# A change to a kernel

A Trainium2 kernel in Tile. Each change is traced through the code before it is run; then its result is given, and at the end why.

## The inputs

From the reference program:

~~~python
D_MODEL = 1024
BATCH = 1
SEQ = 1024
DEPTH = 1
N_M = 4
HD_M = 128
MW = N_M * HD_M
MLSTM_CHUNK = 128
CONV_W = 5
N_A = 4
HD_A = 64
AW = N_A * 2 * HD_A
D_MIX = MW + AW
Q_BLOCK = 128
REL_BUCKETS = 32
REL_MAX_DIST = 128
D_FF = 4 * D_MODEL
EPS = 1e-6
C_QK_M = 0
C_V_M = 2 * MW
C_O_M = 3 * MW
C_G = 4 * MW
C_Q_A = C_G + 4 * N_M
C_K_A = C_Q_A + AW
C_V_A = C_K_A + AW
D_IN = C_V_A + AW
kernel_name = 'hybrid_mlstm_diffattn_block'
_drawn_inputs = setup_inputs
def setup_inputs(seed: int = 0) -> dict:
    key = jax.random.key(seed)
    ks = jax.random.split(key, 20)
    f32 = jnp.float32
    nrm = lambda k, s, sc: jax.random.normal(k, s, f32) * sc
    forget_base = jnp.array([0.0, 1.0, 0.0, 1.0], f32)[:, None] * jnp.linspace(3.0, 6.0, N_M, dtype=f32)[None, :]
    return {
        'x': nrm(ks[0], (BATCH, SEQ, D_MODEL), 1.0),
        'norm1_g': 1.0 + nrm(ks[1], (DEPTH, D_MODEL), 0.02),
        'w_in': nrm(ks[2], (DEPTH, D_MODEL, D_IN), D_MODEL ** -0.5),
        'conv_w': nrm(ks[3], (DEPTH, CONV_W, 2 * MW), CONV_W ** -0.5),
        'conv_b': nrm(ks[4], (DEPTH, 2 * MW), 0.01),
        'gate_b': forget_base[None] + nrm(ks[5], (DEPTH, 4, N_M), 0.1),
        'mlstm_norm_g': 1.0 + nrm(ks[6], (DEPTH, MW), 0.02),
        'q_norm_g': 1.0 + nrm(ks[7], (DEPTH, HD_A), 0.02),
        'k_norm_g': 1.0 + nrm(ks[8], (DEPTH, HD_A), 0.02),
        'lambdas': nrm(ks[9], (DEPTH, 4, HD_A), 0.1),
        'diff_norm_g': 1.0 + nrm(ks[10], (DEPTH, AW), 0.02),
        'rel_bias': nrm(ks[11], (REL_BUCKETS, N_A), 0.5),
        'w_out': nrm(ks[12], (DEPTH, D_MIX, D_MODEL), D_MIX ** -0.5),
        'norm2_g': 1.0 + nrm(ks[13], (DEPTH, D_MODEL), 0.02),
        'w_ff1': nrm(ks[14], (DEPTH, D_MODEL, D_FF), D_MODEL ** -0.5),
        'w_ff2': nrm(ks[15], (DEPTH, D_FF, D_MODEL), D_FF ** -0.5),
    }
def setup_inputs(seed=0):
    import zlib
    import numpy as np
    out = dict(_drawn_inputs(seed))
    spreads = {}
    factors = {'conv_b': 8.0,
     'mlstm_norm_g': 7.942,
     'q_norm_g': 5.437,
     'k_norm_g': 5.831,
     'lambdas': 5.165,
     'diff_norm_g': 5.466,
     'norm2_g': 3.322}
    for name, (base, spread) in spreads.items():
        noise = np.random.default_rng([zlib.crc32(name.encode()), seed]).standard_normal(out[name].shape)
        drawn = base * np.exp(spread * noise) if base else spread * noise
        out[name] = __import__('jax').numpy.asarray(drawn.astype(out[name].dtype))
    for name, factor in factors.items():
        out[name] = (out[name] * factor).astype(out[name].dtype)
    return out
~~~

## The kernel

This version passes the check below. Parts that the changes do not touch are left out, as marked.

~~~python
import heapq
import math
from contextlib import ExitStack, nullcontext
import concourse.bass as bass
import concourse.tile as tile
from concourse import mybir
from concourse._compat import with_exitstack
from concourse.masks import make_identity
F32 = mybir.dt.float32
F32R = mybir.dt.float32r
AF = mybir.ActivationFunctionType
ALU = mybir.AluOpType
PSUM = bass.MemoryType.PSUM
P = 128
# ... lines 15 to 19 left out
HB = 512
# ... lines 21 to 47 left out
        before = [set() for _ in jobs]
        after = [set() for _ in jobs]
# ... lines 50 to 76 left out
        latest, at, t = [None] * n, {}, 4.9
# ... lines 78 to 121 left out
def hybrid_block_kernel(ctx: ExitStack, tc: tile.TileContext, xT, xR, w_v, w_k, w_c, w_va, w_qg, w_o, w_1, w_2, w_2q, vec, rel, outT):
# ... lines 123 to 223 left out
    for name, slots, ctx2 in (("wpool2", (0, 1), w2ctx), ("wpool3", (2, 3, 4), wctx)):
# ... lines 225 to 258 left out
    with tc.tile_pool(reuse_waits="tile", name="ps0", bufs=1, space=PSUM) as ps0:
# ... lines 260 to 280 left out
        stp.tile([P, 32], F32, name="above")
# ... lines 282 to 328 left out
        def split(dst, x, at, name, g=None, both=True):
# ... lines 330 to 356 left out
        def wsplit2(name, slots, j, x, at, first=False):
# ... lines 358 to 365 left out
        def product(to, a, an, name, slots, start, stop, first=False):
# ... lines 367 to 532 left out
        for i, slot in enumerate((0, 1, 2, 4)):
# ... lines 534 to 616 left out
    def when(t, f, *args):
        heapq.heappush(table, (t + moved.get(len(made), 0.0), len(made), f, args))
        made.append(t)
# ... lines 620 to 749 left out
        for (rows, _), at in zip(dirs, (P - 1, 0)):
# ... lines 751 to 791 left out
        for (rows, _), at in zip(dirs, (P - 1, 0)):
# ... lines 793 to 902 left out
    def g_room(h):
        raw = wraw.tile([P, 1056], F32, tag="raw", name=f"raw_o{h}", bufs=2)
# ... lines 905 to 1112 left out
        for j, k, some in turn:
# ... lines 1114 to 1161 left out
    for tag, bufs in (("pl", 2), ("pav", 1), ("pw", 1)):
# ... lines 1163 to 1223 left out
        it.ats[j2] = at = tpool.tile([P, HB], F32, tag="at", name=f"at{it.qb}{it.h}{j2}", bufs=4)
# ... lines 1225 to 1233 left out
        it.on = tpool.tile([P, P], F32, tag="on", name=f"on{it.qb}{it.h}", bufs=6)
# ... lines 1235 to 1284 left out
    def split_ahead(tiles, src, lo_eng, t, pre, floor=-99.0):
# ... lines 1286 to 1302 left out
            T = gate_w[h] if h < 2 else split_ahead(lambda h=h: w_tiles(f"o{h}"), w_c[8 + h], nc.gpsimd, w_at[h], "P")
# ... lines 1304 to 1336 left out
    def swap():
        nonlocal ypool, yq, y, cctx, opool
# ... lines 1339 to 1341 left out
        ypool = ctx.enter_context(tc.tile_pool(reuse_waits="tile", name="ypool", bufs=1))
        yq = [[ypool.tile([P, 2, HB], F32, tag=f"y0_{j}", name=f"y0_{j}") for j in range(KT // 2)]]
        y = [[yq[0][n // 2][:, n % 2] for n in range(KT)]]
        cctx = ExitStack()
        opool = cctx.enter_context(tc.tile_pool(reuse_waits="tile", name="opool", bufs=1))
        mix[1][NH:] = [opool.tile([P, 2, HB], F32R, name=f"mix1{NH + h}") for h in range(NH)]
        load_mix(0)
    ypool = yq = y = cctx = opool = None
# ... lines 1350 to 1422 left out
    def h_part(V, n, first, end):
        if first == 0:
            V[0] = psum1(n)
        k_order = (4, 5, 6, 0, 1, 2, 3, 7)
        hi, lo, _ = V["w"][0]
        for j in range(first, end):
            k = k_order[j]
            kt = slice(k * P, (k + 1) * P)
            mm3(V[0], hi[:, kt], lo[:, kt], mix[1][k][:, 0], mix[1][k][:, 1], j == 0, j == KT - 1)
    def h_room(n):
        nc.sync.dma_start(y[1][n], xT[n][:, HB:])
    def h_add(V, n):
        nc.vector.tensor_tensor(y[1][n], V[0], y[1][n], op=ALU.add)
    def h_square(V, n):
        if n == 0:
            acc[1] = opool.tile([P, HB], F32, tag="yacc1", name="yacc1")
        V["sq"] = acc[1] if n == 0 else opool.tile([P, HB], F32, tag="ysq", name=f"ysq1{n}", bufs=1)
        nc.scalar.activation(V["sq"], y[1][n], AF.Square)
        nc.scalar.dma_start(y_dram[1][n], y[1][n])
    def h_sum(V, n):
        if n > 0:
            nc.vector.tensor_tensor(acc[1], acc[1], V["sq"], op=ALU.add)
    def psum1(n):
        if n < 2:
            return psB.tile([P, HB], F32, tag=("pw", "pa")[n], name=f"pw1{n}", bufs=n + 1)
        return psF.tile([P, HB], F32, tag=f"q{4 + n % 4}", name=f"pw1{n}")
    when(A["LM"], load_mix, 1)
    u = A["HS"]
    parts_at = {0: ((0, 0, 7), (3.5, 7, 8)), 1: ((1.75, 0, 4), (2.75, 4, 7), (3.75, 7, 8))}
    ends = {0: 3.75, 1: 4.0}
    for n in range(2, KT):
        parts_at[n] = ((2 * n, 0, 4), (2 * n + 1, 4, 8))
        ends[n] = 2 * n + 2.0
    def room_at(n):
        return A["HF"] + u * ends[n - 3] + 0.01 if n > 2 else -99.0
    for n in range(KT):
        t = A["HF"] + u * parts_at[n][0][0]
        V = {"w": split_ahead(lambda n=n: w_out(n, 1), w_o[n], nc.vector, t, "H", room_at(n))}
        for p, first, end in parts_at[n]:
            when(A["HF"] + u * p, h_part, V, n, first, end)
        t = A["HF"] + u * ends[n]
        when(max(t + A["HX"], A["S2"] + 0.02), h_room, n)
        when(t + A["HE"], h_add, V, n)
        if 1 <= n < 7:
            f, *args = coarse_sums("a6")[n - 1]
            push((t + A["HE"] + 0.005, 10**6 + 200 + len(table), add_with, (n, f, *args)))
        when(t + A["HQ"], h_square, V, n)
        when(t + A["HA"], h_sum, V, n)
    def run(until):
        while table and table[0][0] < until:
            _, _, f, args = heapq.heappop(table)
            f(*args)
    run(A["S2"])
    tpool.tile([P, 88], F32, name="above")
    bctx.close()
    mctx2, fctx = ExitStack(), ExitStack()
    mpool2 = mctx2.enter_context(tc.tile_pool(reuse_waits="tile", name="mpool2", bufs=1, side="right"))
    y1pool = mctx2.enter_context(tc.tile_pool(reuse_waits="tile", name="y1pool", bufs=1, side="right"))
    xctx = ExitStack()
    xpool = xctx.enter_context(tc.tile_pool(reuse_waits="tile", name="xpool", bufs=1, side="right"))
    yq.append([y1pool.tile([P, 2, HB], F32, tag=f"y1_{j}", name=f"y1_{j}") for j in range(KT // 2)])
    y.append([yq[1][n // 2][:, n % 2] for n in range(KT)])
    def parts(pool, name, shape, tag=None, bufs=1):
        return [pool.tile(shape, F32R, tag=f"{tag or name}{x}", name=f"{name}{x}", bufs=bufs) for x in "hl"]
    def cut_hi(dst, src, idx=slice(None)):
        nc.scalar.activation(dst[0][idx], src, AF.Copy)
    def cut_lo(dst, src, idx=slice(None)):
        nc.vector.tensor_tensor(dst[1][idx], src, dst[0][idx].bitcast(F32), op=ALU.subtract)
    def cut(*args):
        cut_hi(*args)
        cut_lo(*args)
    xf = {i: parts(xpool, f"x{i}", [P, 4, HB]) for i in (1, 2)}
    wa = [parts(mpool2, f"wa{i}", [P, 2, HB]) for i in range(2)]
    wb, we = (parts(mpool2, n, [P, 2, HB]) for n in ("wb", "we"))
    wd = [parts(mpool2, f"wd{i}", [P, HB]) for i in range(2)]
    raw_e, raw_o = {}, {}
    def load_e(c, again=False):
        raw_e[c] = mpool2.tile([P, 2, HB], F32, tag="re", name=f"re{c}{'b' if again else ''}", bufs=2)
        nc.sync.dma_start(raw_e[c].rearrange("p a b -> p (a b)"), w_1[2 * c])
    def load_o(c):
# ... lines 1503 to 1509 stand in the diff
    def normed(l, j):
        for n in (2 * j, 2 * j + 1):
            g = minus_g2 if l == 1 and n < 4 else g2
            nc.vector.scalar_tensor_tensor(y[l][n], y[l][n], g[:, n : n + 1], r2[l], op0=ALU.mult, op1=ALU.mult)
    def block(k, l):
        return [yq[l][2 * k], yq[l][2 * k + 1]]
    def x_part(i, src, j):
        return xf[i], src[j], (slice(None), slice(2 * j, 2 * j + 2))
    psctx.close()
    psF = ctx.enter_context(tc.tile_pool(reuse_waits="tile", name="psF", bufs=1, space=PSUM))
    norms = row_norms(0)
    when(A["N0"], next, norms)
    when(A["N1"], next, norms, None)
    for j in range(4):
        t = A["XN"] + j * A["XD"]
        when(t, normed, 0, j)
        when(t + A["XH"], lambda a: cut_hi(*a), x_part(1 + j // 2, block(j // 2, 0), j % 2))
        when(t + A["XL"], lambda a: cut_lo(*a), x_part(1 + j // 2, block(j // 2, 0), j % 2))
        t = A["WN"] + j * A["WD"]
        when(A["RE"] if j < 2 else t - 2 * A["WD"] + A["WL"] + 0.01, load_e, j)
        when(t, lambda c: cut_hi(w_a(c), raw_e[c]), j)
        when(t + A["WL"], lambda c: cut_lo(w_a(c), raw_e[c]), j)
    run(1e9)
    order.close()
    cctx.close()
    x2pool = fctx.enter_context(tc.tile_pool(reuse_waits="tile", name="x2pool", bufs=1))
    xf |= {i: parts(x2pool, f"x{i}", [P, 4, HB]) for i in (3, 6, 5, 7, 4)}
    order = ctx.enter_context(ExitStack())
# ... lines 1538 to 1545 stand in the diff
        table.append((t + moved.get(len(table), 0.0), len(table), f, args))
    bank = {}
    def product(p, wf, wi, i, start, stop):
        for k in range(4):
            kt = slice(k * P, (k + 1) * P)
            wh, wl = (x[wi][:, kt] for x in wf)
            xh, xl = (x[:, k] for x in xf[i])
            go = start and k == 0
            nc.tensor.matmul(p, wh, xh, start=go, stop=False, skip_group_check=True)
            nc.tensor.matmul(p, wh, xl, start=False, stop=False, skip_group_check=True)
            nc.tensor.matmul(p, wl, xh, start=False, stop=stop and k == 3, skip_group_check=True)
    def psum(c, x):
        q = 4 * (c % 2) + x
        if x == 0 and c < N_FIRST:
            q = (0, 1, 4, 5, 6, 7)[c]
        bank[c, x] = psF.tile([P, HB], F32, tag=f"q{q}", name=f"m{c}_{x}")
        return bank[c, x]
    at = lambda i: (slice(None), i)
    ops = {
        1: lambda c: product(psum(c, 0), w_a(c), at(0), 1, True, True),
        2: lambda c: product(bank[c, 0], w_a(c), at(1), 2, False, True),
        6: lambda c: product(psum(c, 1), wb, at(0), 6, True, True),
        5: lambda c: product(psum(c, 2), we, at(1), 5, True, True),
        7: lambda c: product(psum(c, 3), we, at(0), 7, True, True),
        3: lambda c: product(bank[c, 2], wb, at(1), 3, False, True),
        4: lambda c: product(bank[c, 3], wd[c % 2], at(slice(None)), 4, False, True),
    }
    ends_at, begin = {}, {}
    for c in range(N_FIRST):
        when(max(2 * c - 1, 0), ops[1], c)
        ends_at[1, c] = max(2 * c, 1)
        t = min(2 * c + 2, 2 * N_FIRST - 1)
        when(t, ops[2], c)
        ends_at[2, c] = t + 1
    t = 2 * N_FIRST
    for c in range(N_PAIR):
        begin[c] = t
        last = (1, 6, 2, 5, 7, 3, 4)
        for i in (6, 5, 7, 3, 4) if c < N_FIRST else last if c == N_PAIR - 1 else (1, 6, 5, 7, 2, 3, 4):
            when(t, ops[i], c)
            t += 1
            ends_at[i, c] = t
    begin[N_PAIR] = T2 = t
    t1, tv, tw, sq1, sq2, gs1, gs2 = {}, {}, {}, {}, {}, {}, {}
    sub, add = ALU.subtract, ALU.add
    def mlp_tile(tag, c, bufs=1):
        return mpool2.tile([P, HB], F32, tag=tag, name=f"{tag}_{c}", bufs=bufs)
    def store(i, c, src, eng=nc.sync):
        eng.dma_start(g_dram[i - 1][c // 2][c % 2], src)
    def relu2(t, src=None, to=None):
        nc.scalar.activation(t, t if src is None else src, AF.Relu)
        nc.scalar.activation(t, t, AF.Square)
        if to is not None:
            store(*to, t, nc.scalar)
    def keep1(c):
        t1[c] = mlp_tile("x1", c, 2)
        nc.scalar.activation(t1[c], bank[c, 0], AF.Copy)
    def first_sq1(c):
        sq1[c] = mlp_tile("w" if c in (3, 5) else "v", f"s{c}")[:, None]
        relu2(sq1[c][:, 0], bank[c, 0], (1, c))
    def new_sq1(c):
        sq1[c] = y1pool.tile([P, 2, HB], F32, tag="y1_0", name=f"sq1_{c}")
    def s11(c):
        new_sq1(c)
        relu2(sq1[c][:, 0], bank[c, 0], (1, c))
    def again_x1(c):
        t1[c] = mlp_tile("x1", f"b{c}", 2)
        nc.sync.dma_start(t1[c], x_dram[c])
    def again_s11(c):
        new_sq1(c)
        nc.sync.dma_start(sq1[c][:, 0], g_dram[0][c // 2][c % 2])
    def make_v(c):
        tv[c] = mlp_tile("v", c)
        nc.vector.tensor_tensor(tv[c], bank[c, 1], t1[c], op=sub)
    def make_w(c):
        tw[c] = mlp_tile("w", c)
        nc.vector.tensor_tensor(tw[c], tv[c], bank[c, 2], op=sub)
    def c22(c):
        pool, tag = (ypool, "y0_1") if c in (1, 3, 5) else (y1pool, "y1_1")
        sq2[c] = pool.tile([P, 2, HB], F32, tag=tag, name=f"sq2_{c}")
        nc.vector.tensor_tensor(sq2[c][:, 1], tw[c], bank[c, 3], op=sub)
    def c12(c):
        nc.vector.tensor_tensor(sq1[c][:, 1], bank[c, 2], tv[c], op=sub)
# ... lines 1629 to 1635 stand in the diff
        gs2[c] = y1pool.tile([P, 2, HB], F32, tag="y1_3", name=f"gs2_{c}")
        nc.vector.tensor_tensor(gs2[c][:, 0], sq2[c][:, 1], gs1[c][:, 1], op=add)
    def sums3(c):
        nc.vector.tensor_tensor(gs2[c][:, 1], gs2[c][:, 0], sq2[c][:, 0], op=sub)
    for c in range(N_PAIR):
        e = {i: ends_at[i, c] + 0.01 for i in ops}
        when(e[1], keep1, c)
        if c < N_FIRST:
            when(e[1] + 0.6, lambda c: nc.sync.dma_start(x_dram[c], t1[c]), c)
            when(e[2], first_sq1, c)
            when(begin[c] - (0.6 if c > 0 else 2), again_x1, c)
            when(begin[c] + 1.2, again_s11, c)
        else:
            when(e[2], s11, c)
        when(e[6], make_v, c)
        when(e[5], make_w, c)
        when(e[7], c22, c)
        when(e[7] + 0.3, lambda c: relu2(sq2[c][:, 1], to=(3, c)), c)
        d = c == N_PAIR - 1
        late = 1.35 if d else 0
        when(e[3] + late, c12, c)
        when(e[3] + 0.3 + late, lambda c: relu2(sq1[c][:, 1]), c)
        when(e[4] + late, c21, c)
        when(e[4] + 0.3 + late, lambda c: relu2(sq2[c][:, 0], to=(2, c)), c)
        when(e[4] + (7.5 if d else 0.28), sums1, c)
        when(e[4] + (10.5 if d else 0.8), sums2, c)
        when(e[4] + (14 if d else 1.3 if c + 1 < N_FIRST else 1.4), sums3, c)
        for d, i, f in ((0.9, 7, lambda c: gs1[c][:, 0]), (0.95, 5, lambda c: gs1[c][:, 1]),
                        (1.3, 6, lambda c: gs2[c][:, 0]), (1.9, 4, lambda c: gs2[c][:, 1])):
            when(e[4] + d + (10 if c == N_PAIR - 1 and i == 6 else 14 if c == N_PAIR - 1 else 0), lambda c, i, f: store(i, c, f(c)), c, i, f)
    def sum_s(c):
        nc.vector.tensor_tensor(raw_o[c][:, 1], raw_o[c][:, 0], raw_o[c][:, 1], op=add)
    def sum_7(c):
        nc.vector.tensor_tensor(raw_o[c][:, 0], raw_o[c][:, 0], raw_e[c][:, 0], op=add)
    def sum_u(c):
        nc.vector.tensor_tensor(raw_e[c][:, 0], raw_e[c][:, 0], raw_o[c][:, 1], op=add)
    def sum_3(c):
        nc.vector.tensor_tensor(raw_e[c][:, 1], raw_e[c][:, 1], raw_e[c][:, 0], op=add)
    parts_of = {
        "a": lambda c: (w_a(c), raw_e[c]),
        "d": lambda c: (wd[c % 2], raw_o[c][:, 1]),
        "u": lambda c: (wb, raw_e[c][:, 0], at(0)),
        "3": lambda c: (wb, raw_e[c][:, 1], at(1)),
        "e": lambda c: (we, raw_o[c]),
    }
    def when_cut(hi, lo, x, c):
        when(hi, lambda: cut_hi(*parts_of[x](c)))
        when(lo, lambda: cut_lo(*parts_of[x](c)))
    def when_sum(t, f, c):
        when(t, f, c)
    for n in range(1, N_PAIR):
        b = begin[n - 1]
        if n == 1:
            when_cut(b + 2.2, b + 2.5, "d", n)
            when(b + 2.5, sum_s, n)
            when(b + 2.6, sum_7, n)
            when(b + 3.1, sum_u, n)
            when_cut(b + 3.45, b + 4.3, "u", n)
            when(b + 4.4, sum_3, n)
            when_cut(b + 3.8, b + 5.35, "e", n)
            when_cut(b + 5.4, b + 5.9, "3", n)
        elif n <= N_FIRST:
            when_cut(b + 0.9, b + 1.55, "d", n)
            when(b + 1.6, sum_s, n)
            when(b + 2.3, sum_7, n)
            when(b + 2.31, sum_u, n)
            when_cut(b + 2.55, b + 2.8, "u", n)
            when(b + 3.3, sum_3, n)
            when_cut(b + 2.9, b + 3.55, "e", n)
            when_cut(b + 4.02, b + 4.25, "3", n)
        else:
            when_cut(b + 2.5, b + 3.3, "d", n)
            when(b + 3.35, sum_s, n)
            when(b + 4.3, sum_7, n)
            when(b + 4.35, sum_u, n)
            when(b + 4.4, sum_3, n)
            when_cut(b + 5.3, b + 5.6, "e", n)
            when_cut(b + 5.8, b + 6.2, "u", n)
            when_cut(b + 7.5, b + 8.1, "3", n)
        if n >= N_FIRST:
            when_cut(b + 1.5, b + 2.1, "a", n)
        if n + 2 < N_PAIR:
            when(begin[n] + (0.95 if n == 1 else -0.4 if n <= N_FIRST else 1.2), load_e, n + 2, n + 2 < N_FIRST)
            when(begin[n] + (0.95 if n == 1 else -0.8), load_o, n + 2)
    b11, b21, b12, b22 = block(0, 0), block(1, 0), block(0, 1), block(1, 1)
    def diff(out, a, b, op, j):
        nc.vector.tensor_tensor(out[j], a[j], b[j], op=op)
    def raise_by(out, a, j):
        nc.gpsimd.dma_start(out[j], a[j], accum_op=ALU.add)
    norms = row_norms(1)
    when(0.95, next, norms)
    when(1.95, next, norms, None)
    for j, t in enumerate((2.4, 3.6, 4.1, 4.6)):
        when(t, normed, 1, j)
    when(0.1, load_e, 4)
    when(0.2, load_o, 0)
    when_cut(3.0, 3.2, "a", 4)
    when(3.1, load_e, 5)
    when_cut(5.0, 5.15, "a", 5)
    when(5.0, load_e, 0, True)
    when(7.0, load_e, 1, True)
    def when_x(hi, lo, i, src, j):
        when(hi, lambda: cut_hi(*x_part(i, src, j)))
        when(lo, lambda: cut_lo(*x_part(i, src, j)))
    for j in range(2):
        d = 0.45 * j
        when(4.95 + d, diff, b11, b11, b12, add, j)
        when_x(5.1 + d, 7.3 + d, 3, b22, j)
        when(5.45 + 0.01 * j, raise_by, b12, b22, j)
        when(7.0 + 0.01 * j, raise_by, b11, b22, j)
        when_x(10.2 + 0.1 * j, 10.4 + 0.6 * j, 6, b11, j)
        when_x(5.65 + d, 6.3 + d, 5, b11, j)
        when_x(8.9 + 0.1 * j, 9.0 + 0.02 * j, 7, b12, j)
        when(12.33 + 0.03 * j, diff, b21, b11, b21, sub, j)
        when_x(12.42 + 0.03 * j, 14.5 + 0.02 * j, 4, b21, j)
    when_cut(8.2, 10.05, "d", 0)
    when(10.1, sum_s, 0)
    when(10.2, sum_7, 0)
    when(10.3, sum_u, 0)
    when_cut(10.5, 10.95, "u", 0)
# ... lines 1756 to 1762 stand in the diff
    P_ORDER = (1, 2, 7, 5, 6, 4, 3)
    U2 = 1.035
    steps = []
    coarse = [(one, 0, j) for one in (6, 7, 5) for j in range(NJ)]
    for two in (1, 2, 3, 4):
        if two == 1:
            steps += [coarse.pop(0)]
        for n, p in enumerate(P_ORDER):
            steps += [(two, p, q) for q in range(2)]
            if (two, n) not in ((2, 6), (3, 6), (4, 1), (4, 3), (4, 6)) and coarse:
                steps += [coarse.pop(0)]
    step_at, t = [], T2
    for i, p, _ in steps:
        step_at.append(t)
        t += U2 if p else 2
    step_at.append(t)
    nth, rank = {}, []
    for i, p, _ in steps:
        rank.append(nth.setdefault(p > 0, 0))
        nth[p > 0] += 1
    place = {x: s for s, x in enumerate(steps)}
    end_of = {i: step_at[max(s for s, x in enumerate(steps) if x[0] == i) + 1] for i in range(1, 8)}
    zpools = {}
    wide, zbx = {}, {}
    def open_za():
        xctx.close()
        zpools["a"] = mctx2.enter_context(tc.tile_pool(reuse_waits="tile", name="zapool", bufs=1, side="right"))
        wide[1] = [zpools["a"].tile([P, 4, 2, HB], F32, tag=f"A{q}", name=f"wide1{q}") for q in range(2)]
    def open_z():
        fctx.close()
        zpools["z"] = ctx.enter_context(tc.tile_pool(reuse_waits="tile", name="zpool", bufs=1))
        zp["w"].append(parts(zpools["z"], "zw", [P, 2, HB]))
        zp["g"].append(parts(zpools["z"], "zg", [P, 2, HB]))
    def add_row(x):
        table.append(x)
    copier[0] = nc.sync
    def pairs(first, each, what):
        for n, (copy, more) in enumerate(zip(*what)):
            for x, d in ((copy, -2.6), (more, 0)):
                table.append((first + each * n + d, 10**6 + len(table), x[0], x[1:]))
    pairs(44.2, 3.4, [coarse_sums(f"{x}6")[6:] + coarse_sums(f"{x}3") + coarse_sums(f"{x}5") for x in "ca"])
    when(ends_at[2, N_PAIR - 1], open_za)
    when(T2, open_z)
    zp = {"w": list(wa), "g": [we, wb]}
    def zparts(x, s):
        return zp[x][s % 3]
    def z_tile(name, tag, bufs=1, pool="z"):
        return zpools[pool].tile([P, 2, HB], F32, tag=tag, name=name, bufs=bufs)
    def four(x):
        return x.rearrange("p a b -> p (a b)").rearrange("p (j n) -> p j n", n=256)
    def open_wide(i):
        pool, tag = ("z", "B") if i in (2, 4) else ("a", "A")
        wide[i] = [zpools[pool].tile([P, 4, 2, HB], F32, tag=f"{tag}{q}", name=f"wide{i}{q}") for q in range(2)]
    def load_wide(i, j):
        nc.sync.dma_start(wide[i][j // 4][:, j % 4], g_dram[i - 1][j].rearrange("c p t -> p c t"))
    def load_half(i, j, th):
        sl = slice(th * 256, (th + 1) * 256)
        nc.sync.dma_start(wide[i][j // 4][:, j % 4, :, sl], g_dram[i - 1][j][:, :, sl].rearrange("c p t -> p c t"))
    def quarter(i, q, b, th):
        return wide[i][q][:, :, b, th * 256 : (th + 1) * 256]
    operand = {1: (0, 0), 2: (1, 0), 5: (0, 0), 6: (0, 0), 7: (0, 1), 3: (1, 1), 4: (0, 0)}
    def wide_sum(i, p, q):
        b11, b12, b21, b22 = (quarter(i, q, *x) for x in ((0, 0), (0, 1), (1, 0), (1, 1)))
        out, x, y, op = {5: (b11, b11, b12, sub), 6: (b11, b22, b11, add), 7: (b12, b22, b12, sub), 4: (b11, b11, b21, sub)}[p]
        nc.vector.tensor_tensor(out, x, y, op=op)
    zraw, graw = {}, {}
    held = {}
    def load_w(s):
        i, p, x = steps[s]
        if p == 1 and i in (1, 3) or s == 0:
            t = mpool2.tile([P, 2, HB], F32, tag="re" if s == 0 or x == 0 else "ro", name=f"zw{s}", bufs=2 if s == 0 or x == 0 else 1)
        elif p == 1:
            t = z_tile(f"zw{s}", "rc", 2)
        else:
            t = z_tile(f"zw{s}", "zt", 4)
        if p == 1:
            held[i, x] = t
        zraw[s] = t
        if p:
            (nc.gpsimd if 3 <= s < 6 else nc.sync).dma_start(four(t), w2_fine(i, *{1: (0, 0), 2: (0, 1), 4: (1, 1), 5: (1, 1)}[p], x))
# ... lines 1843 to 1849 left out
    def fetch(s):
        i, _, j = steps[s]
        graw[s] = ypool.tile([P, 2, HB], F32, tag=f"y0_{(rank[s] + 1) % 4}", name=f"g{i}_{j}")
# ... lines 1853 to 1900 left out
    def pair_tile(d, name, tag, k):
        d[k] = y1pool.tile([P, 2, HB], F32, tag=f"y1_{tag + k}", name=f"{name}{k}")
# ... lines 1903 to 2114 left out
~~~

## The check

Each version is built for the chip and then run in the instruction-level simulator with its race detector on. The run must end, and the outputs must be finite and agree with the reference within bounds. A version can fail by a data race, a semaphore race, a deadlock, NaN or inf, wrong values, a read of memory that it has not written, or a refusal by the build. The simulator fills memory that was never written with NaN and refuses most reads of bytes that still belong to an earlier tile. Tile gives a tile its slot at its first write; tiles of one tag take their slots in the order in which the code first writes them, while other ready work may be reordered; a deadlock over slots is found when the kernel is built.

## Change 1, to the kernel above

~~~diff
--- before.py
+++ after.py
@@ -1503,7 +1503,8 @@
         if c % 2 == 0:
             raw_o[c] = mpool2.tile([P, 2, HB], F32, tag="ro", name=f"ro{c}")
         else:
-            raw_o[c] = ypool.tile([P, 2, HB], F32, tag="y0_0", name=f"ro{c}")
+            pool, tag = (y1pool, "y1_2") if c == 1 else (ypool, "y0_0")
+            raw_o[c] = pool.tile([P, 2, HB], F32, tag=tag, name=f"ro{c}")
         nc.sync.dma_start(raw_o[c].rearrange("p a b -> p (a b)"), w_1[2 * c + 1])
     def w_a(c):
         return (*wa, wb, we)[c] if c < 4 else wa[c % 2]
@@ -1538,8 +1539,13 @@
     order.enter_context(tc.manual_schedule())
     moved = {
         15: 0.182, 117: 0.641, 118: 0.463, 119: -0.067, 125: 0.086, 127: 2.061, 131: 1.462, 137: -0.345, 139: -0.54,
-        147: -0.499, 159: -0.024, 403: 0.444, 404: 0.722, 405: 0.71, 406: 0.304, 417: -0.257, 418: -0.02,
+        147: -0.499, 159: -0.024,     417: -0.257, 418: -0.02,
         446: -0.049, 478: 0.543, 581: 0.182, 600: 0.109,
+        402: -4.200,
+        403: -4.146,
+        404: -4.138,
+        405: -4.230,
+        406: -4.716,
     }
     table = []
     def when(t, f, *args):
@@ -1629,7 +1635,8 @@
     def c21(c):
         nc.vector.tensor_tensor(sq2[c][:, 0], tv[c], bank[c, 3], op=sub)
     def sums1(c):
-        gs1[c] = y1pool.tile([P, 2, HB], F32, tag="y1_2", name=f"gs1_{c}")
+        pool, tag = (ypool, "y0_2") if c == 0 else (y1pool, "y1_2")
+        gs1[c] = pool.tile([P, 2, HB], F32, tag=tag, name=f"gs1_{c}")
         nc.vector.tensor_tensor(gs1[c][:, 0], sq2[c][:, 1], sq1[c][:, 1], op=sub)
         nc.vector.tensor_tensor(gs1[c][:, 1], sq1[c][:, 0], sq1[c][:, 1], op=sub)
     def sums2(c):
@@ -1756,7 +1763,7 @@
     when_cut(10.95, 11.8, "e", 0)
     when(12.3, sum_3, 0)
     when_cut(12.4, 13.66, "3", 0)
-    when(12.2, load_o, 1)
+    when(8.0, load_o, 1)
     when(12.5, load_o, 2)
     when(13.2, load_e, 2, True)
     NJ = N_PAIR // 2
~~~

### Trace

**Step 1. The diff, hunk by hunk.**
- `load_o`: `raw_o[1]` moves from `ypool` tag `y0_0` to `y1pool` tag `y1_2`. Its shape stays `[P, 2, HB]` F32.
- `moved`: the shifts of entries 403 to 406 change, and 402 gains one.
- `sums1`: `gs1[0]` moves from `y1_2` to `ypool` tag `y0_2`.
- `load_o(1)` is scheduled at 8.0 instead of 12.2, on the sync queue.

**Step 2. Which entries are 402 to 406?**
The second `when` appends with key `len(table)`, so call order gives the index. The constants come first. `(0, 1, 4, 5, 6, 7)[c]` under `c < N_FIRST` allows at most six, and `wide` holds 2 x 4 values of j with two c each, which suggests `N_PAIR` = 16.

With 6 and 16:
- The first loop adds 2 x 6 = 12 entries.
- The `ops` loop adds 6 x 5 + 10 x 7 = 100, which reaches 112.
- The `keep1` loop adds 1 + 4 + 4 + 4 + 3 + 4 = 20 for c < 6 and 17 otherwise, so 120 + 170 = 290, which reaches 402.

Entry 402 is thus the first entry of n = 1, and five consecutive keys starting exactly there fit the constants. `begin[0]` is 12, so:
- 402, `cut_hi` "d" of 1: 14.2 - 4.2 = 10.0
- 403, `cut_lo` "d": 14.5 - 4.146 = 10.354
- 404, `sum_s(1)`: 14.5 - 4.138 = 10.362
- 405, `sum_7(1)`: 14.6 - 4.23 = 10.37
- 406, `sum_u(1)`: 15.1 - 4.716 = 10.384

The order among the five is kept. The diff adds and removes no entry, so no other key slides.

**Step 3. Is `raw_o[1]` loaded before these five read it?**
Entry 402 reads `raw_o[1][:, 1]` at 10.0, and `load_o(1)` is now at 8.0. Its own index lies beyond 627, where `moved` has no key. At the old 12.2 the dictionary lookup would have failed; at 8.0 the name exists, and the DMA is an earlier writer of the tile that the cut reads.

`raw_e[1]` is read by 405 and 406. It comes from `when(7.0, load_e, 1, True)`, ahead of 10.37. Its slot in `re` (two slots, order 4, 5, 0b, 1b) was that of `raw_e[5]`, last read by `when_cut(5.0, 5.15, "a", 5)`. Both sources are in place.

**Step 4. Do the early sums destroy something still wanted?**
- `sum_s(1)` overwrites `raw_o[1][:, 1]` at 10.362, after both "d" cuts have read the raw value.
- `sum_7` reads `raw_e[1][:, 0]` at 10.37, before `sum_u` replaces it at 10.384.
- The later readers are "u" at 15.45 and 16.3, `sum_3` at 16.4, "e" at 15.8 and 17.35, and "3" at 17.4 and 17.9. They want the summed values, as before.
- The "a" cut of `raw_e[1]` used the first load, in the earlier phase.

So the arithmetic for n = 1 is unchanged.

**Step 5. Is `wd[1]` free at 10.0?**
The "d" cut writes `wd[c % 2]`. Its reader for c = 1 is `ops[4]` at `begin[1]` + 4 = 21. Before 10.0 the only other "d" cut is that of 0, which uses `wd[0]`. The next "d" into slot 1 is n = 3, at `begin[2]` + 0.9 = 22.9, after that product has been issued. No conflict arises.

**Step 6. Is `y1_2` free at 8.0?**
`y1_2` holds `yq[1][2]`, and `block(1, 1)` makes that `b22[0]`. Its readers are:
- x3 hi at 5.1 and lo at 7.3
- `raise_by(b12, b22, 0)` at 5.45
- `raise_by(b11, b22, 0)` at 7.0

Its last writer is `normed(1, 2)` at 4.1. The j = 1 entries, as late as 7.75, read `b22[1]`, which is `y1_3`.

Every reader of `b22[0]` is therefore issued before 8.0. The two raises are GpSimd DMAs, and issue order would not order them with a sync-queue DMA. The Trainium skill's DMA page says only a completion semaphore orders two DMAs. Here the new tile takes the slot of a tile whose release depends on all its accessors, so the load waits for those DMA reads as well as the Vector cut. The hazard is covered.

**Step 7. Can that wait on the sync queue close a cycle?**
Sync holds `load_o(1)` until the 7.0 raise and the 7.3 cut end. The raise needs the reads of `b11[0]` by x5 at 5.65 and 6.3 and the diff at 4.95.

The sync work queued behind includes the `x_dram` stores for c = 4 and 5 (8.61, 10.61) and `again_x1(0)` at 10.0. `keep1(4)` at 8.01 takes the slot freed by the c = 2 store at 4.61, ahead of the load. `keep1(5)` at 10.01 needs the 8.61 store, but nothing that frees `y1_2` comes after 8.0. The waits point backwards in time only.

ScalarE stalls at 10.0 and VectorE at 10.354 until the load lands. Neither stall stands in front of something the load needs. This is a timing cost, no deadlock.

**Step 8. Who takes `y1_2` next?**
`gs1[0]` would have done so at 17.376, which is now avoided. `gs1[1]` comes at `ends_at[4, 1]` = 22, so 22.29. The last read of `raw_o[1]` is "e" lo at 17.35, so the slot is released by an instruction issued well before.

**Step 9. Is `y0_2` free for `gs1[0]`?**
`y0_2` is `yq[0][2]`, that is `b21[0]`. It is last written by `diff` at 12.33 and read by x4 hi at 12.42 and lo at 14.5. `sums1(0)` is entry 125, at 17.01 + 0.28 + 0.086 = 17.376.

Its readers go by the name `gs1[c]`: `sums2` at 17.81 and the stores at 17.91 and 17.96. `sums1` writes both halves before those.

The other printed user of the tag is `fetch`, through `y0_{(rank[s] + 1) % 4}`, first at rank 1. Its scheduling lines are left out; the steps it serves start at T2 = 112. `ypool` is open, since `c22(1)` uses it, and the shape is that of the tag. Both inputs and the output are fp32 in SBUF, legal on VectorE.

**Step 10. And `y0_0` without `raw_o[1]`?**
Its next tile is `raw_o[3]` at 17.95. `b11[0]` is last read by `diff` at 12.33, so the slot frees earlier than before. No pool grows, because every tag named already exists at that size.

**Step 11. Weighing.**
Nothing found fails. The riskiest new access is the DMA of `raw_o[1]` into `b22[0]`'s bytes at 8.0, beside the accumulating DMA of 7.0. What closes it is `when(7.0 + 0.01 * j, raise_by, b11, b22, j)` together with the 7.3 cut, both issued earlier and both accessors of the released tile. Unseen lines around `fetch` leave a small doubt. The forecast is a pass.

Verdict before the run: it passes the check (chance of passing: 88 in 100).

### Result

The version passed the check.

## Why change 1 passed

A near version deadlocked:

~~~text
DeadlockException: Deadlock detected!
Tile gs1_15_8840 (needed by I-8841, InstTensorTensor from kernel.py::1638) is waiting for a slot of tag 'y0_0' of pool 'ypool' (bufs=1); all of that tag's slots are held by g6_3_8769.
Tile zx0_8872 (needed by I-8873, InstActivation from kernel.py::1938) is waiting for a slot of tag 'y1_0' of pool 'y1pool' (bufs=1); all of that tag's slots are held by sq1_15_8555.
If the tiles on a line above must be live at the same time, raise bufs= for their tag or give some of them another tag.
  line 2115, in kernel: with tile.TileContext(nc) as tc:
~~~

From that version to this one:

~~~diff
--- before.py
+++ after.py
@@ -1504,5 +1504,6 @@
             raw_o[c] = mpool2.tile([P, 2, HB], F32, tag="ro", name=f"ro{c}")
         else:
-            raw_o[c] = y1pool.tile([P, 2, HB], F32, tag="y1_2", name=f"ro{c}")
+            pool, tag = (y1pool, "y1_2") if c == 1 else (ypool, "y0_0")
+            raw_o[c] = pool.tile([P, 2, HB], F32, tag=tag, name=f"ro{c}")
         nc.sync.dma_start(raw_o[c].rearrange("p a b -> p (a b)"), w_1[2 * c + 1])
     def w_a(c):
@@ -1541,9 +1542,9 @@
         147: -0.499, 159: -0.024,     417: -0.257, 418: -0.02,
         446: -0.049, 478: 0.543, 581: 0.182, 600: 0.109,
-        402: 0.000,
-        403: 0.444,
-        404: 0.722,
-        405: 0.630,
-        406: 0.144,
+        402: -4.200,
+        403: -4.146,
+        404: -4.138,
+        405: -4.230,
+        406: -4.716,
     }
     table = []
@@ -1635,5 +1636,6 @@
         nc.vector.tensor_tensor(sq2[c][:, 0], tv[c], bank[c, 3], op=sub)
     def sums1(c):
-        gs1[c] = ypool.tile([P, 2, HB], F32, tag="y0_0", name=f"gs1_{c}")
+        pool, tag = (ypool, "y0_2") if c == 0 else (y1pool, "y1_2")
+        gs1[c] = pool.tile([P, 2, HB], F32, tag=tag, name=f"gs1_{c}")
         nc.vector.tensor_tensor(gs1[c][:, 0], sq2[c][:, 1], sq1[c][:, 1], op=sub)
         nc.vector.tensor_tensor(gs1[c][:, 1], sq1[c][:, 0], sq1[c][:, 1], op=sub)
@@ -1762,5 +1764,5 @@
     when(12.3, sum_3, 0)
     when_cut(12.4, 13.66, "3", 0)
-    when(12.2, load_o, 1)
+    when(8.0, load_o, 1)
     when(12.5, load_o, 2)
     when(13.2, load_e, 2, True)
~~~

The place most open to a break is the tag that `gs1` shares with later tiles. This version sends only c = 0 there: `pool, tag = (ypool, "y0_2") if c == 0 else (y1pool, "y1_2")`. `gs1[0]` is written at 17.376 and its last listed store is issued at 17.96. That is long before T2 = 112, where the steps that `fetch` serves begin, though its schedule is left out.

The near version put every `gs1` in `y0_0`. `fetch` uses `y0_{(rank[s] + 1) % 4}`; `g6_3` has rank 3, hence `y0_0`, the tile that the message names as holder. `sums1(15)`, at 112.01 + 7.5 = 119.51, could not get the slot. It is also a reader of `sq1_15`, so `y1_0` stayed held and `zx0` waited. That `g6_3` in turn waits on work behind `zx0` is likely; the closing lines are left out.

Here `gs1_15` takes `y1_2`, a tag that `fetch` never names. Of the tiles that the change moves, only `raw_o[1]` joins it, last read at 17.35, before `gs1[1]` at 22.29; the later odd `raw_o` stay in `y0_0`. `pair_tile` names `y1_` tags too, with its calls left out, but the kernel before the change already had every `gs1` in `y1_2` and passed. The deciding rule, that a tile waits for its tag's slot to be released, is stated by the message.

On a chip. No chip run of this version is shown, and a pass in the simulator leaves that open.

The trace in hindsight. Step 9 decided it: `gs1[0]` alone moves to `y0_2`, at 17.376, clear of the printed readers of `b21[0]`; step 8 closes the other side of the swap. Recounted: 12 + 100 + 290 = 402 entries, T2 = 112, `gs1[1]` at 22.29. Step 9 rested on the left-out schedule of `fetch`, and step 2 took six and sixteen from printed hints; the name `gs1_15` in the message fits the sixteen. The pass settles the open doubt about `fetch` for the build and the simulator. The trace did not ask what a late `gs1`, such as that of c = 15, would have met in a `ypool` tag, which is what the near version shows.

To carry over. When a tile made in a loop moves to another single-slot tag, list that tag's later users and check the loop's last trip against them, since a late first write can wait on a tile whose release depends on that same work.
